# A change to a kernel

A Trainium2 kernel in Tile. Each change is traced through the code before it is run; then its result is given, and at the end why.

## The inputs

From the reference program:

~~~python
D_MODEL = 1024
BATCH = 1
SEQ = 2048
DEPTH = 1
CHUNK = 64
D_S5 = D_MODEL // 2
D_RWKV = D_MODEL - D_S5
S5_GROUP = 16
S5_GROUPS = D_S5 // S5_GROUP
S5_STATE = 64
RWKV_HEAD = 64
RWKV_HEADS = D_RWKV // RWKV_HEAD
W_RANK = 64
A_RANK = 64
G_RANK = 128
N_RW_COLS = 3 * D_RWKV + W_RANK + A_RANK + G_RANK
N_PROJ = D_S5 + N_RW_COLS
D_FF = 4 * D_MODEL
RMS_EPS = 1e-6
GN_EPS = 64e-5
DT_MIN = 1e-3
DT_MAX = 1e-1
kernel_name = "hymba_s5_rwkv7_sandwich_block"
_first_inputs = setup_inputs
_narrow_inputs = setup_inputs
~~~

The reference program's inputs, by name, type and shape:

~~~text
x: float32 [1, 2048, 1024]
g_pre_mix: float32 [1, 1024]
w_in: float32 [1, 1024, 2304]
s5_lam_re: float32 [1, 32, 64]
s5_lam_im: float32 [1, 32, 64]
s5_log_dt: float32 [1, 32]
s5_b_re: float32 [1, 32, 64, 16]
s5_b_im: float32 [1, 32, 64, 16]
s5_c_re: float32 [1, 32, 16, 64]
s5_c_im: float32 [1, 32, 16, 64]
s5_d: float32 [1, 512]
s5_w_glu: float32 [1, 512, 512]
s5_b_glu: float32 [1, 512]
rw_mu: float32 [1, 1792]
rw_w0: float32 [1, 512]
rw_w_up: float32 [1, 64, 512]
rw_a0: float32 [1, 512]
rw_a_up: float32 [1, 64, 512]
rw_g_up: float32 [1, 128, 512]
rw_k_k: float32 [1, 512]
rw_k_a: float32 [1, 512]
rw_r_k: float32 [1, 8, 64]
rw_gn_w: float32 [1, 512]
rw_gn_b: float32 [1, 512]
w_out: float32 [1, 1024, 1024]
g_post_mix: float32 [1, 1024]
g_pre_mlp: float32 [1, 1024]
w_ff_up: float32 [1, 1024, 4096]
w_ff_down: float32 [1, 4096, 1024]
g_post_mlp: float32 [1, 1024]
~~~

## The kernel

This version passes the check below. Parts that the changes do not touch are left out, as marked.

~~~python
import collections
import heapq
import math
from contextlib import ExitStack
import numpy as np
import concourse.bass as bass
import concourse.tile as tile
from concourse import mybir
F32 = mybir.dt.float32
F32R = mybir.dt.float32r
I32 = mybir.dt.int32
AF = mybir.ActivationFunctionType
# ... lines 13 to 16 left out
SEQ, DM, DFF = 2048, 1024, 4096
BLK = 512
# ... lines 19 to 30 left out
NPAR = _o
# ... lines 32 to 44 left out
def constants():
    c = np.zeros((128, NCON), np.float32)
    p = np.arange(128)
    def put(n, v):
        o, w = CO[n]
        c[:, o:o + w] = v
# ... lines 51 to 71 left out
class Engine:
    def __init__(self, chip, name, eng):
        self.chip, self.name, self.eng = chip, name, eng
    def __getattr__(self, op):
        def f(*args, **kw):
# ... lines 77 to 80 left out
            for k, v in kw.items():
                if isinstance(v, bass.AP):
                    (outs if k in ("out", "accum_out") else ins).append(v)
            if self.chip.peek is not None:
                self.chip.peek.append((self.name, outs, ins))
                return
            getattr(self.eng, op)(*args, **kw)
            self.chip.count(self.name, op, outs, ins, kw)
        return f
class Chip:
    def __init__(self, nc):
        self.nc, self.peek = nc, None
        self.free, self.ready, self.used = collections.defaultdict(float), {}, {}
        for n in ("tensor", "vector", "scalar", "gpsimd", "sync"):
# ... lines 95 to 100 stand in the diff
        if e == "tensor":
# ... lines 102 to 108 stand in the diff
            two = psum or op not in ("tensor_scalar", "tensor_copy", "memset")
            return 66 + (1.04 if two else 0.53) * n
        if e == "scalar":
            return (50 if psum else 93) + 0.835 * n + 90 * isinstance(kw.get("bias", kw.get("scale")), bass.AP)
        if e == "gpsimd":
            return 150.0 * n if kw.get("op") == ALU.pow else 70 + 2.26 * n
        return 470
    TICK, WARM = 10240 / 3, 3060
    def warm(self, t):
        return self.cols[int(t / self.TICK) - 1] >= self.WARM
    def needy(self, margin):
        t = self.free["tensor"]
        k = int(t / self.TICK)
        need = (self.WARM - self.cols[k]) * (0.42 if self.cols[k - 1] >= self.WARM else 0.84)
# ... lines 123 to 142 left out
    def count(self, e, op, outs, ins, kw):
# ... lines 144 to 156 left out
        end = self.pe(t, d, op, outs, ins, kw) if e == "tensor" else t + d
        self.free[e] = end
        if e == "sync":
            n = outs[0].nbytes
            self.dma = max(self.dma, t + 1150) + (n() if callable(n) else n) / 357
            end = self.dma + 780
# ... lines 163 to 167 left out
        if e != "sync":
            self.last = max(self.last, end)
# ... lines 170 to 174 left out
OFFSETS = {'s5_tables': -42, 's5_params': -636, 'norms': 352, 'inputs': -39, 'finals': 189, 'rwouts': -897, 'substitutes': -68, 'dense': -786, 'posts': -468, 'hns': 688, 's5_lane': 899, 'chains': -22, 'zfirst': 166, 'inverses': 214, 's5_setup': 208, 'toks': 77, 'gramss': -173}
class K:
    def __init__(self, tc, a, out):
        self.tc, self.nc, self.a, self.out = tc, Chip(tc.nc), a, out
        self.ctx = ExitStack()
        self.eq, self.done, self.closed, self.slots = [], {}, set(), {}
        self.kept = [[self.w_loads(), 0.0, 5.3, None], [self.w_splits(), 0.0, 5.6, None]]
# ... lines 182 to 188 stand in the diff
            for e in self.eq:
                busy |= e[3] | e[4]
# ... lines 191 to 197 stand in the diff
        self.reuse(x, pool, ring, bufs)
        live.add(x.name)
        n = 1
        for d in shape[1:]:
            n *= d
        x = x[0:shape[0], 0:n]
        if len(shape) == 3:
            x = x.rearrange("p (a b) -> p a b", b=shape[2])
        return x
    def take(self, *shape):
        try:
            next(self.tt(*shape))
# ... lines 210 to 212 left out
    def close(self, *xs):
        for x in xs:
            self.closed.add(x.name)
    def t(self, pool, shape, tag, dt=F32, bufs=None):
        kw = {} if bufs is None else {"bufs": bufs}
        x = pool.tile(list(shape), dt, tag=tag, name=tag, **kw)
        self.reuse(x, pool, tag, bufs or pool.bufs)
        return x
# ... lines 221 to 225 left out
    def setup(self):
        nc, a = self.nc, self.a
        self.cp = self.pool("const")
        self.wp = self.pool("w", 3)
        self.ap = self.pool("act", 8)
        self.dr = self.pool("dram", space=DRAM)
# ... lines 232 to 236 left out
        par = self.t(self.cp, [128, NPAR], "par")
        self.par = lambda n, j=0: par[:, PCOL[n] + j:PCOL[n] + j + 1]
        self.parw = lambda n, w: par[:, PCOL[n]:PCOL[n] + w]
        self.loads = [(con, a["con"]), (par, a["par"])]
        self.rstd2 = self.t(self.cp, [128, 16], "rstd2")
        self.hT = self.t(self.dr, [DM, SEQ], "hT")
        self.yT = self.t(self.dr, [512, SEQ], "yT")
# ... lines 244 to 249 stand in the diff
        self.s5c = self.t(self.dr, [16, 128, 2, 256], "s5c")
        self.s5k = self.t(self.cp, [128, 7, 32], "s5k")
        self.s5d = self.t(self.cp, [16, 32], "s5d")
    def derived(self):
        nc, a = self.nc, self.a
        d = self.t(self.cp, [128, 40], "der")
        self.der = {}
        o, steps = 0, []
        for n, src, w, m, b in (("omu", "mu", 14, -1.0, 1.0), ("w0h", "w0", 4, 0.5, 0.0), ("a0h", "a0", 4, 0.5, 0.0),
                                ("kah", "ka", 4, 0.5, 0.0), ("ka1", "ka", 4, -0.5, 1.0), ("bgh", "bglu", 4, 0.5, 0.0)):
            self.der[n] = d[:, o:o + w]
            steps.append((self.der[n], self.parw(src, w), m, b))
            o += w
        raws = []
        for n in ("wa_up", "g_up"):
            raw = self.t(self.ep, [128, BLK], "xc_", bufs=2).rearrange("p (a b) -> p a b", b=128)
# ... lines 266 to 286 left out
    def later(self, f, flag=None, first=False):
# ... lines 288 to 295 left out
    def need(self, *flags):
        for flag in flags:
            if flag not in self.done or self.done[flag] > self.now:
                yield flag
    def fire(self, *flags):
        for flag in flags:
            self.done[flag] = self.nc.last
    def bank(self, tag, shape=(128, BLK), flag=None):
        ring, pool, n = self.banks[tag]
        while len(ring) == n and not self.done.get(ring[0], 1e12) <= self.now:
            yield ring[0]
        if len(ring) == n:
            ring.popleft()
        ring.append(flag)
        return self.t(pool, shape, tag)
# ... lines 311 to 314 left out
        for i, (f, flag, e, ins, outs, own, soon) in enumerate(self.eq):
# ... lines 316 to 330 left out
    def merge(self, streams):
# ... lines 332 to 334 left out
        while any(x not in self.kept for x in h) or self.eq:
# ... lines 336 to 340 left out
            if e and (x is None or e[0] <= x[1]):
                f, flag = self.eq[e[1]][:2]
# ... lines 343 to 380 left out
    def split(self, hi, lo, src, scale=None, eng=None):
        nc = self.nc
        if scale is None:
            nc.scalar.activation(out=hi, in_=src, func=AF.Copy)
            (eng or nc.vector).tensor_tensor(out=lo, in0=src, in1=hi.bitcast(F32), op=ALU.subtract)
        else:
            nc.scalar.activation(out=hi, in_=src, func=AF.Copy, scale=scale)
            nc.vector.scalar_tensor_tensor(out=lo, in0=src, scalar=scale, in1=hi.bitcast(F32),
                                           op0=ALU.mult, op1=ALU.subtract)
    def w_loads(self):
        for i, src in enumerate(self.wl):
            if i >= 3:
                yield from self.need(("ws", i - 3))
            raw = self.t(self.wp, [128, 4, 128], "raw")
# ... lines 395 to 398 left out
    def w_splits(self):
        for i in range(len(self.wl)):
# ... lines 401 to 403 left out
            raw = self.wraw.pop(i)
# ... lines 405 to 412 left out
    def product(self, ps, act, nw, flag=None, first=None):
        nc = self.nc
        for i in range(nw):
            yield from self.need(("ws", self.wi))
            whi, wlo = self.whl.pop(self.wi)
            for k in range(4):
# ... lines 419 to 424 left out
                nc.tensor.matmul(ps, lhsT=whi[:, k], rhs=x[1], start=False, stop=False)
                yield
                nc.tensor.matmul(ps, lhsT=wlo[:, k], rhs=x[0], start=False, stop=l)
                if flag:
                    self.fire(flag + (4 * i + k,))
                if k == 3:
                    self.fire(("wu", self.wi))
                    self.wi += 1
                yield
    def rstd(self, ss, out, n=DM, eps=RMS_EPS):
        nc = self.nc
        w = ss.shape[1]
# ... lines 437 to 443 stand in the diff
            dg = self.t(self.sm, [128, 128], "diag", bufs=2 if self.dyn else 1)
            nc.vector.tensor_scalar(out=dg, in0=self.ident, scalar1=r4[:, tt:tt + 1], scalar2=None, op0=ALU.mult)
# ... lines 446 to 452 stand in the diff
    def phase1(self, blocks=NB):
        nc, a = self.nc, self.a
        cx = ExitStack()
        with cx:
            self.sm = self.pool("small", 1, ctx=cx)
            self.ep = self.pool("elem", 1, ctx=cx)
            self.rings = {"t": (self.pool("tmp", TR, ctx=cx), TR, 520, set()), "s": (self.pool("s5", SR, ctx=cx), SR, 264, set())}
            self.up = self.pool("unit", 2, ctx=cx)
            self.pmm = self.pool("pmm", 2, PSUM, cx)
            self.pgr = self.pool("pgr", GR, PSUM, cx)
            self.ppo = self.pool("ppo", 1, PSUM, cx)
            self.pcu = self.pool("pcu", 2, PSUM, cx)
            p1 = self.p1 = self.pool("p1c", 1, ctx=cx)
# ... lines 466 to 479 left out
            order = []
# ... lines 481 to 486 left out
            self.xs = [self.take(128, BLK) for _ in range(8)]
            for k, x in enumerate(self.xs):
                nc.sync.dma_start(out=x, in_=a["xT"][k * 128:(k + 1) * 128, 0:BLK])
            for x, src in self.loads:
                nc.sync.dma_start(out=x, in_=src)
            for x in self.half + [self.g16, self.yc] + self.st:
                nc.gpsimd.memset(x, 0.0)
            two = lambda w, ms: [w[m][:, 4 * i:4 * i + 4] for m in ms for i in range(2)]
            self.wl = two(a["w_in"], order)
            glu = [a["w_glu"][m] for m in range(4)]
            out = two(a["w_out"], range(8))
            self.wl += out[1::2] * (NB - 1)
# ... lines 499 to 511 stand in the diff
            self.merge([self.derived(), self.chains(), self.norms(), self.inverses(), self.substitutes(), self.toks(), self.inputs(), self.gramss(), self.preps(), self.s5_params(), self.s5_setup(),
                        self.s5_tables(), self.s5_lane(0), self.s5_lane(1), self.s5_lane(2), self.s5_lane(3), self.rwouts(), self.zfirst()])
    def chains(self):
        for u in self.units:
            yield from self.chain(u)
# ... lines 517 to 531 left out
    def first(self):
        nc, a = self.nc, self.a
        xs = self.xs
        ss = yield from self.tt(128, BLK)
# ... lines 536 to 544 left out
        ps = yield from self.bank("gr", (128, 4, 2), ("x0", 0))
# ... lines 546 to 548 left out
        r4 = self.t(self.sm, [128, 4], "rstdx")
# ... lines 550 to 555 left out
        self.rb[0] = yield from self.bcast(r4, ("bc", 0))
# ... lines 557 to 577 left out
    def norm(self, b):
        nc, a = self.nc, self.a
        t0 = b * BLK
        ss = self.t(self.sm, [128, 8], "ssx")
        xs = {}
        def load(q):
            xs[q] = self.t(self.ep, [128, BLK], "xc_", bufs=2)
            r0 = t0 + (q // 2) * 128
            nc.sync.dma_start(out=xs[q], in_=a["x"][r0:r0 + 128, (q % 2) * 512:(q % 2) * 512 + 512])
# ... lines 587 to 594 left out
        r4 = self.t(self.sm, [128, 4], "rstdx")
# ... lines 596 to 599 left out
        self.rb[b] = yield from self.bcast(r4, ("bc", b))
    def act_split(self, b):
# ... lines 602 to 604 left out
        xs = {}
        def load(k):
            xs[k] = self.t(self.ep, [128, BLK], "xc_", bufs=2)
            nc.sync.dma_start(out=xs[k], in_=a["xT"][k * 128:(k + 1) * 128, t0:t0 + BLK])
# ... lines 609 to 624 left out
    def proj(self, flag, last=None, first=None):
        ps = yield from self.bank("mm", flag=flag)
        yield from self.product(ps, self.act, 2, last, first)
        return ps
    def shifted(self, ps, m, flag=None):
# ... lines 630 to 632 left out
        t1 = yield from self.tt(128, BLK)
# ... lines 634 to 647 left out
        mm, (whi, wlo) = self.nc.tensor.matmul, self.lora[n]
# ... lines 649 to 655 left out
        nc, L = self.nc, self.later
        yield from self.need(("in", self.ub, 0))
        self.act = self.nact
        ps = yield from self.proj(("xwa", self.ub), first=("in", self.ub))
# ... lines 660 to 668 left out
        ps = yield from self.proj(("xg0", self.ub))
# ... lines 670 to 690 left out
    def prep(self, u):
        nc, L = self.nc, self.later
        ep, up = self.ep, self.up
# ... lines 694 to 696 left out
        fl = lambda x: x.rearrange("p c t -> p (c t)")
# ... lines 698 to 756 left out
        def in_k():
# ... lines 758 to 760 left out
            sq = yield from self.tt(128, BLK)
# ... lines 762 to 772 left out
        def in_r():
            kr, be, kkr, sq, kn = out["k"]
# ... lines 775 to 779 left out
            rb = yield from self.tt(128, 8, 64)
# ... lines 781 to 801 left out
        def in_n():
            kr, be, kkr, sq, kn = out["k"]
            rk, rb = out["r"]
# ... lines 805 to 823 left out
    def grams(self, u):
        nc, L, up = self.nc, self.later, self.up
# ... lines 826 to 833 left out
        wr, lb, at = u["wr"], u["lb"], u["at"] = [], [], []
# ... lines 835 to 878 left out
        ps = yield from self.bank("gr", (128, 4, 2, 64), ("sv", s))
# ... lines 880 to 894 left out
        for bk in range(4):
# ... lines 896 to 913 left out
    def inverse(self, u):
        nc, ep, s = self.nc, self.ep, u["s"]
        yield from self.need(("yd", s))
        at, yd, yc, g16, half = u["at"], u["yd"], self.yc, self.g16, self.half[u["j"] % 2]
# ... lines 918 to 921 left out
        for bk in range(4):
# ... lines 923 to 928 left out
        def transpose(n):
            xc = self.t(ep, [128, 16, 32], "xc")
            nc.vector.transpose(out=xc[64:n].rearrange("p c t -> p (c t)"), in_=yc[64:n].rearrange("p c t -> p (c t)"))
            return xc
# ... lines 933 to 947 left out
        for bk in range(2):
# ... lines 949 to 968 left out
        for bk in range(2):
# ... lines 970 to 981 left out
    def chain(self, u):
# ... lines 983 to 991 left out
        for c in range(8):
# ... lines 993 to 996 left out
            ss = cu[0:64, 256:384].rearrange("p (h v) -> p h v", h=2)
            for h in range(2):
                nc.tensor.matmul(uo[:, h, :], lhsT=wr[q][:, h, i, :], rhs=sv[q][:, h, i, :], start=h == 0, stop=False,
                                 skip_group_check=True)
# ... lines 1001 to 1010 left out
            for h in range(2):
                nc.tensor.matmul(us[:, h, :], lhsT=yb[:, 8 * h + c, :], rhs=rs[:, h, :], start=False, stop=True,
                                 skip_group_check=True)
# ... lines 1014 to 1019 left out
            for h in range(2):
                nc.tensor.matmul(ss[:, h, :], lhsT=bet[q][:, i, 64 * h:64 * h + 64], rhs=sv[q][:, h, i, :], start=False, stop=True,
                                 skip_group_check=True)
# ... lines 1023 to 1057 left out
        ps = yield from self.bank("gr", flag=("gn", s))
# ... lines 1059 to 1072 left out
    def s5_params(self):
        nc, a, up = self.nc, self.a, self.up
# ... lines 1075 to 1079 left out
        R = [m.rearrange("p a b -> p (a b)")[:, 512 * i:512 * i + 512] for m, _ in self.lanes for i in range(2)]
# ... lines 1081 to 1090 left out
        def par(*gs):
            gs = list(gs)
            while gs:
                for g in list(gs):
                    try:
                        next(g)
                    except StopIteration:
                        gs.remove(g)
                yield
        def ts(out, x, s1, s2=None, op0=MUL, op1=ADD):
            v.tensor_scalar(out=out, in0=x, scalar1=s1, scalar2=s2, op0=op0, **({} if s2 is None else {"op1": op1}))
        def tt(out, x, y, op):
            v.tensor_tensor(out=out, in0=x, in1=y, op=op)
# ... lines 1104 to 1183 left out
        h2, ps, pc = W[2][:, 0:288], W[2][:, 288:576], W[2][:, 576:864]
# ... lines 1185 to 1213 left out
        put = lambda e, t: nc.sync.dma_start(out=pd[:, e], in_=t)
        def cmul(T, o, n, xr, xi, m):
            A, B = ([y[:, 0:32 * n].rearrange("p (g c) -> p g c", c=n) for y in m])
# ... lines 1217 to 1224 left out
        def factors():
# ... lines 1226 to 1249 left out
            x1, x2, t1, t2 = R[4:8]
# ... lines 1251 to 1458 left out
        ps = yield from self.bank("gr", (128, 2, 128), ("sv_", hf, p))
# ... lines 1460 to 1484 left out
        ps = yield from self.bank("gr", (128, 2, 128), ("sy", hf, p))
# ... lines 1486 to 1502 left out
    def rwouts(self):
        nc = self.nc
        yield from self.need(*(("act", self.blocks - 1, k) for k in range(8)))
        A = [(self.t(self.ap, [128, BLK], "ahi", F32R), self.t(self.ap, [128, BLK], "alo", F32R)) for _ in range(4)]
        L = self.later
        for b in range(NB - 1):
            yield from self.need(*(("yT", 4 * b + j) for j in range(4)))
            for k in range(4):
# ... lines 1511 to 1514 left out
                L(lambda y=y, hi=hi, lo=lo: nc.vector.tensor_tensor(out=lo, in0=y, in1=hi.bitcast(F32), op=ALU.subtract),
                  ("rwi", b, k))
                self.close(y)
            for m in range(8):
                ps = yield from self.bank("mm", flag=("rwo", b, m))
                yield from self.product(ps, A, 1, first=("rwi", b))
                o = yield from self.tt(128, BLK)
                L(lambda o=o, ps=ps: nc.scalar.copy(o, ps), ("rwo", b, m))
                L(lambda o=o, m=m, b=b: nc.sync.dma_start(out=self.mixT[b][128 * m:128 * m + 128], in_=o))
                self.close(o)
    def phase2(self):
        nc = self.nc
        cx = ExitStack()
# ... lines 1528 to 1545 stand in the diff
        return x, y
    def zfirst(self):
        self.zact, self.z2 = ([[] for _ in range(NB)] for _ in range(2))
        yield from self.need(*(("act", self.blocks - 1, k) for k in range(8)))
        yield from self.need(*(("s5h", i) for i in range(NL)))
        for k in range(4):
            hi, lo = (self.t(self.ap, [128, BLK], n, F32R) for n in ("ahi", "alo"))
            yield from self.zin(0, k, hi, lo)
    def s5in(self):
        for b in range(1, NB):
            if b >= 2:
                yield from self.need(("go", b - 2))
            for k in range(4):
                hi, lo = yield from self.hl()
                yield from self.zin(b, k, hi.bitcast(F32R), lo.bitcast(F32R))
    def zin(self, b, k, hi, lo):
        nc, L = self.nc, self.later
# ... lines 1563 to 1580 left out
    def rwin(self):
        nc, L = self.nc, self.later
        for b in (NB - 1,):
            yield from self.need(("oo", b - 2))
            for k in range(4):
                y = yield from self.tt(128, BLK)
                nc.sync.dma_start(out=y, in_=self.yT[128 * k:128 * k + 128, BLK * b:BLK * b + BLK])
                hi, lo = yield from self.hl()
                L(lambda y=y, hi=hi: nc.scalar.activation(out=hi.bitcast(F32R), in_=y, func=AF.Copy))
                L(lambda y=y, hi=hi, lo=lo: nc.gpsimd.tensor_tensor(out=lo.bitcast(F32R), in0=y, in1=hi, op=ALU.subtract),
                  ("rw", b, k))
                self.close(y)
                self.yact[b].append((hi, lo))
                yield
    def dense(self):
        yield from self.glu(0)
        for b in range(NB):
# ... lines 1598 to 1609 stand in the diff
        nc, L = self.nc, self.later
        yield from self.need(("z", b, 0))
        z2 = self.z2[b]
        if b == 0:
            for hi, lo in self.zact[0]:
                z = yield from self.tt(128, BLK)
                L(lambda z=z, hi=hi, lo=lo: nc.gpsimd.tensor_tensor(out=z, in0=hi.bitcast(F32), in1=lo.bitcast(F32), op=ALU.add))
                z2.append(z)
        f = 1.0 if b else 2.0
        out = []
        for m in range(4):
            ps = yield from self.bank("mm", flag=("glu", b, m))
            yield from self.product(ps, self.zact[b], 1, first=("z", b) if m == 0 else None)
# ... lines 1623 to 1641 left out
    def wout(self, b):
        nc, L = self.nc, self.later
        sq = yield from self.tt(128, BLK)
        ss = yield from self.tt(128, BLK)
# ... lines 1646 to 1671 left out
        ps = yield from self.bank("gr", (128, 4, 2), flag)
# ... lines 1673 to 1680 left out
    def posts(self):
        nc, L = self.nc, self.later
        for b in range(NB):
            cols = slice(BLK * b, BLK * b + BLK)
            yield from self.need(("mix", b, 7))
            xs = []
            for m in range(8):
                x = yield from self.tt(128, BLK)
                nc.sync.dma_start(out=x, in_=self.a["xT"][128 * m:128 * m + 128, cols])
                xs.append(x)
            ss = self.mixs[b]
            yield 600.0
            r4 = self.t(self.sm, [128, 4], "r4")
            yield from self.tsum(ss, ("ms", b), r4)
            rb = yield from self.bcast(r4, ("mb", b))
            sq = yield from self.hl()
            for m in range(8):
                x, h, q = xs[m], self.mix[b][m], ss if m == 0 else sq[m % 2]
                L(lambda h=h, m=m, rb=rb: nc.vector.scalar_tensor_tensor(out=h, in0=h, scalar=self.par("gpost", m), in1=rb,
                                                                  op0=ALU.mult, op1=ALU.mult))
                L(lambda h=h, x=x: nc.vector.tensor_tensor(out=h, in0=h, in1=x, op=ALU.add))
                L(lambda h=h, m=m, cols=cols: nc.sync.dma_start(out=self.hT[128 * m:128 * m + 128, cols], in_=h),
                  ("hw", b, m))
                L(lambda h=h, q=q: nc.scalar.activation(out=q, in_=h, func=AF.Square))
                self.close(x, h)
                if m:
                    L(lambda q=q, ss=ss: nc.vector.tensor_tensor(out=ss, in0=ss, in1=q, op=ALU.add),
                      ("hsum", b) if m == 7 else None)
            yield from self.need(("hsum", b))
            yield 600.0
# ... lines 1711 to 1856 stand in the diff
        k.setup()
        with tc.manual_schedule():
            k.phase1()
            k.phase2()
def host_inputs(I):
    I = {k: np.asarray(v) for k, v in I.items()}
    o = {}
    c = np.ascontiguousarray
    x = I["x"][0]
    o["x"] = c(x)
    o["xT"] = c(x.T)
    def tiles(w, nk):
        n = w.shape[1] // 128
        return c(w.reshape(nk, 128, n, 128).transpose(2, 1, 0, 3))
    o["w_in"] = tiles(I["w_in"][0], 8)
# ... lines 1872 to 1879 stand in the diff
    names = {"gpm": "g_pre_mix", "mu": "rw_mu", "w0": "rw_w0", "a0": "rw_a0", "kk": "rw_k_k", "ka": "rw_k_a",
             "rk": "rw_r_k", "gnw": "rw_gn_w", "gnb": "rw_gn_b", "bglu": "s5_b_glu", "gpost": "g_post_mix",
             "gpmlp": "g_pre_mlp", "gpostm": "g_post_mlp"}
    o["par"] = c(np.concatenate([cols(I[names[n]][0].reshape(-1)) for n in PCOL], 1))
    two = lambda x, y: np.concatenate([x, y], 0)
    lam = [I["s5_lam_re"][0].T, I["s5_lam_im"][0].T, np.broadcast_to(I["s5_log_dt"][0], (64, 32))]
    lam = np.stack(lam, 1)
    o["s5p"] = c(two(lam, lam))
    br, bi = (I["s5_b_" + n][0].transpose(1, 0, 2).reshape(64, 512) for n in ("re", "im"))
    cr, ci = (I["s5_c_" + n][0].transpose(2, 0, 1).reshape(64, 512) for n in ("re", "im"))
    o["s5b1"], o["s5b2"], o["s5c1"], o["s5c2"] = c(two(br, bi)), c(two(bi, br)), c(two(cr, ci)), c(two(ci, cr))
    o["s5d"] = c(I["s5_d"][0].reshape(32, 16).T)
# ... lines 1892 to 1908 left out
~~~

## The check

Each version is built for the chip and then run in the instruction-level simulator with its race detector on. The run must end, and the outputs must be finite and agree with the reference within bounds. A version can fail by a data race, a semaphore race, a deadlock, NaN or inf, wrong values, a read of memory that it has not written, or a refusal by the build. The simulator fills memory that was never written with NaN and refuses most reads of bytes that still belong to an earlier tile. Tile gives a tile its slot at its first write; tiles of one tag take their slots in the order in which the code first writes them, while other ready work may be reordered; a deadlock over slots is found when the kernel is built.

## Change 1, to the kernel above

~~~diff
--- before.py
+++ after.py
@@ -95,6 +95,7 @@
             setattr(self, n, Engine(self, n, getattr(nc, n)))
         self.old, self.dma = {}, 0.0
         self.last, self.cols = 0.0, collections.defaultdict(float)
+        self.pass_ = 0.42
     def price(self, e, op, outs, ins, kw):
         n = max(x.free_size() for x in outs[:1] + ins)
         psum = any(x.space == PSUM for x in ins)
@@ -102,7 +103,7 @@
             if op == "transpose":
                 return 0.84 * outs[0].free_size()
             n = kw["rhs"].free_size()
-            return 0.42 * n if kw["rhs"].dtype == F32R else 1.68 * max(n, kw["lhsT"].free_size())
+            return self.pass_ * n if kw["rhs"].dtype == F32R else 1.68 * max(n, kw["lhsT"].free_size())
         if e == "vector":
             if op == "reciprocal":
                 return 70 + 6.25 * n
@@ -182,7 +183,7 @@
     def pool(self, name, bufs=1, space=None, ctx=None):
         kw = {} if space is None else {"space": space}
         return (ctx or self.ctx).enter_context(self.tc.tile_pool(name=name, bufs=bufs, **kw))
-    def tt(self, *shape, ring="t"):
+    def tt(self, *shape, ring="t", spare=0):
         pool, bufs, width, live = self.rings[ring]
         while True:
             busy = set()
@@ -191,7 +192,7 @@
             for n in list(live):
                 if n in self.closed and n not in busy:
                     live.discard(n)
-            if len(live) < bufs:
+            if len(live) < bufs - spare:
                 break
             yield "poll"
         x = pool.tile([128, width], F32, tag=ring, name=ring)
@@ -244,6 +245,8 @@
         self.uT = self.t(self.dr, [512, 8, SEQ // 8], "uT")
         self.sT = self.t(self.dr, [512, 8, SEQ // 8], "sT")
         self.mixT = [self.t(self.dr, [DM, BLK], f"mixT{b}") for b in range(NB - 1)]
+        self.xT = [self.t(self.dr, [7, 4, 128, BLK], f"xT{i}") for i in range(2)]
+        self.fT = [self.t(self.dr, [16, 7, 128, BLK], f"fT{i}") for i in range(2)]
         self.pd = self.t(self.dr, [128, 9, 512], "pd")
         self.tz = [self.t(self.dr, [2, 128, 128], f"tz{i}") for i in range(4)]
         self.s5m = self.t(self.dr, [16, 128, 4, 256], "s5m")
@@ -437,7 +440,7 @@
         v = self.t(self.sm, [128, w], "rstd_v")
         nc.gpsimd.tensor_scalar(out=v, in0=ss, scalar1=1.0 / n, scalar2=eps, op0=ALU.mult, op1=ALU.add)
         nc.gpsimd.tensor_tensor(out=out, in0=v, in1=self.mhalf[:, 0:w], op=ALU.pow)
-    def bcast(self, r4, flag):
+    def bcast(self, r4, flag, o=None):
         nc = self.nc
         ps = yield from self.bank("gr", flag=flag)
         for tt in range(4):
@@ -446,7 +449,8 @@
             yield
             nc.tensor.matmul(ps[:, tt * 128:(tt + 1) * 128], lhsT=self.con("ones"), rhs=dg, start=True, stop=True)
         yield
-        o = self.t(self.sm, [128, 512], "rbc")
+        if o is None:
+            o = self.t(self.sm, [128, 512], "rbc")
         nc.scalar.copy(o, ps)
         self.fire(flag)
         return o
@@ -499,13 +503,9 @@
             self.wl += glu
             for b in range(NB):
                 self.wl += (glu + out[0::2] if b + 1 < NB else out)
-            for _ in range(2):
-                for fg in range(16):
-                    self.wl += two(a["w_up"], (2 * fg, 2 * fg + 1))
-                    if fg:
-                        self.wl += [a["w_down"][fg - 1, i] for i in range(4)]
-                self.wl += [a["w_down"][15, i] for i in range(4)]
-            self.wl += [a["w_down"][15, i] for i in range(4)]
+            up = [[w for m in (2 * fg, 2 * fg + 1) for w in two(a["w_up"], (m,))] for fg in range(16)]
+            down = [[a["w_down"][g, q, i] for i in range(4)] for g in range(8) for q in range(2)]
+            self.sets = up + up + down + down
             self.wi, self.wraw, self.whl = 0, {}, {}
             self.units = [dict(b=b, j=j, s=4 * b + j) for b in range(blocks) for j in range(4)]
             self.blocks = blocks
@@ -1528,18 +1528,20 @@
         with cx:
             self.sm = self.pool("small2", 2, ctx=cx)
             self.look, self.dyn = 40, True
-            self.rings = {"t": (self.pool("tmp2", 66, ctx=cx), 66, 512, set())}
+            self.rings = {"t": (self.pool("tmp2", 73, ctx=cx), 73, 512, set())}
             pmm = self.pool("pmm2", 6, PSUM, cx)
             pgr = self.pool("pgr2", 2, PSUM, cx)
             self.banks = {"mm": (collections.deque(), pmm, 6), "gr": (collections.deque(), pgr, 2)}
             self.mhalf = self.t(self.sm, [128, 8], "mhalf", bufs=1)
             nc.vector.memset(self.mhalf, -0.5)
+            nc.pass_ = 0.455
             self.yact, self.mix, self.mixs = ([[] for _ in range(NB)] for _ in range(3))
             self.hs = [None] * NB
-            self.hact = [{}, {}]
-            self.acc = [{}, {}]
-            self.fs = {}
-            self.merge([self.dense(), self.posts(), self.hns(), self.finals(), self.rwin(), self.s5in()])
+            self.acc, self.fs, self.ys = [{}, {}], {}, [{}, {}]
+            self.fraw, self.fop = {}, {}
+            self.plan()
+            self.merge([self.dense(), self.posts(), self.hns(), self.finals(), self.rwin(), self.s5in(),
+                        self.f_loads(), self.f_combine(), self.x_loads(), self.x_splits()])
     def hl(self):
         x = yield from self.tt(128, BLK)
         y = yield from self.tt(128, BLK)
@@ -1598,12 +1600,14 @@
             if b + 1 < NB:
                 yield from self.glu(b + 1)
             yield from self.wout(b)
+        self.wn = 0
         for hf in range(2):
             for fg in range(16):
                 yield from self.ffup(hf, fg)
-                if fg:
-                    yield from self.ffdown(hf, fg - 1)
-            yield from self.ffdown(hf, 15, ((0, 1),) if hf == 0 else ((0,), (1,)))
+        for hf in range(2):
+            for g in range(8):
+                for q in range(2):
+                    yield from self.ffdown(hf, g, q)
     def r(self, act):
         return [(x.bitcast(F32R), y.bitcast(F32R)) for x, y in act]
     def glu(self, b):
@@ -1711,146 +1715,324 @@
             yield from self.tsum(ss, ("hs", b), self.rstd2[:, 4 * b:4 * b + 4])
             self.close(ss, *sq)
             self.fire(("h", b))
+    SEQ = (("A11", "B11", "a"), ("S2", "T2", "b"), ("S3", "T3", "c"), ("S1", "T1", "d"),
+           ("A12", "B21", "a"), ("A22", "T4", "c"), ("S4", "B22", "d"))
+    NOPS, NFEED = 8, 21
     def hns(self):
         nc, L = self.nc, self.later
+        at = {b: i for i, (_, b, _) in enumerate(self.SEQ)}
         for hf in range(2):
+            rb = []
             for tb in range(2):
                 b = 2 * hf + tb
                 yield from self.need(("h", b))
+                o = yield from self.tt(128, BLK)
+                rb.append((yield from self.bcast(self.rstd2[:, 4 * b:4 * b + 4], ("hb", b), o)))
+            for k in range(4):
                 if hf:
-                    yield from self.need(("up", 0, 15))
-                rb = yield from self.bcast(self.rstd2[:, 4 * b:4 * b + 4], ("hb", b))
-                for k in range(8):
-                    yield from self.need(("hw", b, k))
-                    x = yield from self.tt(128, BLK)
-                    nc.sync.dma_start(out=x, in_=self.hT[128 * k:128 * k + 128, BLK * b:BLK * b + BLK])
-                    if tb:
-                        hi, lo = (y.bitcast(F32R) for y in (yield from self.hl()))
-                    else:
-                        hi, lo = (self.t(self.ap, [128, BLK], n, F32R) for n in ("ahi", "alo"))
-                    L(lambda x=x, k=k, rb=rb: nc.vector.scalar_tensor_tensor(out=x, in0=x, scalar=self.par("gpmlp", k),
-                                                                             in1=rb, op0=ALU.mult, op1=ALU.mult))
-                    L(lambda x=x, hi=hi: nc.scalar.activation(out=hi, in_=x, func=AF.Copy))
-                    L(lambda x=x, hi=hi, lo=lo: nc.vector.tensor_tensor(out=lo, in0=x, in1=hi.bitcast(F32), op=ALU.subtract),
-                      ("hn", hf, tb, k))
-                    self.close(x)
-                    self.hact[hf][tb, k] = (hi, lo)
+                    yield from self.need(("up", 0, 3 * k + 2))
+                x = []
+                for kk in (k, 4 + k):
+                    for tb in range(2):
+                        b = 2 * hf + tb
+                        yield from self.need(("hw", b, kk))
+                        y = yield from self.tt(128, BLK)
+                        nc.sync.dma_start(out=y, in_=self.hT[128 * kk:128 * kk + 128, BLK * b:BLK * b + BLK])
+                        L(lambda y=y, kk=kk, r=rb[tb]: nc.vector.scalar_tensor_tensor(
+                            out=y, in0=y, scalar=self.par("gpmlp", kk), in1=r, op0=ALU.mult, op1=ALU.mult))
+                        x.append(y)
+                yield from self.sums(x, lambda n: self.xT[hf][at[n], k], lambda n: ("xt", hf, at[n], k))
+                yield
+            self.close(*rb)
+    def sums(self, x, to, flag):
+        nc, L = self.nc, self.later
+        b11, b12, b21, b22 = x
+        put = lambda n, y: L(lambda: nc.sync.dma_start(out=to(n), in_=y), flag(n))
+        sub = lambda o, y, z: L(lambda: nc.vector.tensor_tensor(out=o, in0=y, in1=z, op=ALU.subtract))
+        put("B11", b11)
+        t1 = yield from self.tt(128, BLK)
+        sub(t1, b12, b11)
+        self.close(b11)
+        t2 = yield from self.tt(128, BLK)
+        sub(t2, b22, t1)
+        put("T2", t2)
+        sub(b12, b22, b12)
+        put("T3", b12)
+        self.close(b12)
+        put("T1", t1)
+        self.close(t1)
+        put("B21", b21)
+        t4 = yield from self.tt(128, BLK)
+        sub(t4, b21, t2)
+        self.close(b21, t2)
+        put("T4", t4)
+        self.close(t4)
+        put("B22", b22)
+        self.close(b22)
+    def plan(self):
+        f = self.feed = []
+        for hf in range(2):
+            for j in range(7):
+                for k in range(4):
+                    f.append((("xt", hf, j, k), self.xT[hf][j, k], ("xu", 0, j) if hf else None, ("x", hf, j, k), 4 * j + k < 8))
+        n = 0
+        for hf in range(2):
+            for g in range(8):
+                for j in range(7):
+                    for i in range(2):
+                        room = ("fu", n - self.NFEED) if n >= self.NFEED else ("xu", 1, min(6, n // 3))
+                        f.append((("ft", hf, 2 * g + i, j), self.fT[hf][2 * g + i, j], room, ("f", n), n % self.NFEED < 8))
+                        n += 1
+    def x_loads(self):
+        nc = self.nc
+        for i, (src, at, room, name, fixed) in enumerate(self.feed):
+            yield from self.need(src)
+            if room:
+                yield from self.need(room)
+            if i >= 6:
+                yield from self.need(("xs", i - 6))
+            if fixed:
+                hi, lo = (self.t(self.ap, [128, BLK], n, F32R) for n in ("ahi", "alo"))
+            else:
+                hi, lo = (y.bitcast(F32R) for y in (yield from self.hl()))
+            nc.sync.dma_start(out=lo.bitcast(F32), in_=at)
+            self.fraw[i] = (hi, lo)
+            self.fire(("xl", i))
+            yield
+    def x_splits(self):
+        nc = self.nc
+        for i, (_, _, _, name, _) in enumerate(self.feed):
+            yield from self.need(("xl", i))
+            hi, lo = self.fraw.pop(i)
+            yield lo
+            self.split(hi, lo, lo.bitcast(F32), eng=self.either())
+            self.fop[name] = (hi, lo)
+            self.fire(("xs", i), name)
+            yield
+    def either(self):
+        nc = self.nc
+        return nc.vector if nc.free["vector"] < nc.free["gpsimd"] + 300 else nc.gpsimd
+    def f_loads(self):
+        nc = self.nc
+        for i, s in enumerate(self.sets):
+            if i:
+                yield from self.need(("fc", i - 1))
+            x = {}
+            for n in ("A21", "A22", "A11", "A12"):
+                if n in ("A21", "A11"):
+                    if i == 0:
+                        yield from self.need(("ws", len(self.wl) - 1))
+                    x[n] = self.t(self.wp, [128, 4, 128], "raw")
+                else:
+                    x[n] = yield from self.tt(128, 4, 128)
+                nc.sync.dma_start(out=x[n], in_=s[("A11", "A12", "A21", "A22").index(n)])
+                self.fraw["w", i, n] = x[n]
+                self.fire(("fl", i, n))
+                yield
+    def f_combine(self):
+        nc = self.nc
+        yield from self.need(("wu", len(self.wl) - 1))
+        n = 0
+        for i in range(len(self.sets)):
+            x = {}
+            for b in ("A21", "A22", "A11", "A12"):
+                yield from self.need(("fl", i, b))
+                x[b] = self.fraw.pop(("w", i, b))
+                if b == "A22":
+                    x["S1"] = yield from self.tt(128, 4, 128)
+                    yield x["A21"]
+                    yield x["A22"]
+                    nc.vector.tensor_tensor(out=x["S1"], in0=x["A21"], in1=x["A22"], op=ALU.add)
                     yield
+                if b == "A11":
+                    break
+            for name, _, _ in self.SEQ:
+                if n >= self.NOPS:
+                    yield from self.need(("fwu", n - self.NOPS))
+                if n % self.NOPS < 3:
+                    hi, lo = (self.t(self.wp, [128, 4, 128], t, F32R) for t in ("whi", "wlo"))
+                else:
+                    hi = (yield from self.tt(128, 4, 128)).bitcast(F32R)
+                    lo = (yield from self.tt(128, 4, 128)).bitcast(F32R)
+                if name == "S2":
+                    x["S2"] = yield from self.tt(128, 4, 128)
+                    nc.vector.tensor_tensor(out=x["S2"], in0=x["S1"], in1=x["A11"], op=ALU.subtract)
+                    yield
+                elif name == "S3":
+                    x["S3"] = x["A21"]
+                    nc.vector.tensor_tensor(out=x["S3"], in0=x["A11"], in1=x["A21"], op=ALU.subtract)
+                    self.fire(("fc", i))
+                    yield
+                elif name == "A12":
+                    yield from self.need(("fl", i, "A12"))
+                    x["A12"] = self.fraw.pop(("w", i, "A12"))
+                elif name == "S4":
+                    x["S4"] = x["S2"]
+                    nc.vector.tensor_tensor(out=x["S4"], in0=x["A12"], in1=x["S2"], op=ALU.subtract)
+                    self.close(x["A12"])
+                    yield
+                src = x[name]
+                yield src
+                self.split(hi, lo, src, eng=self.either())
+                if name in ("S1", "A22", "S4"):
+                    self.close(src)
+                self.fop["w", n] = (hi, lo)
+                self.fire(("fw", n))
+                n += 1
+                yield
     def mms(self, ps, w, x, first, last):
         nc = self.nc
-        nc.tensor.matmul(ps, lhsT=w[0], rhs=x[0], start=first, stop=False)
-        yield
-        nc.tensor.matmul(ps, lhsT=w[0], rhs=x[1], start=False, stop=False)
-        yield
-        nc.tensor.matmul(ps, lhsT=w[1], rhs=x[0], start=False, stop=last)
-        yield
-    def weights(self):
-        yield from self.need(("ws", self.wi))
-        return self.whl.pop(self.wi)
-    def wdone(self):
-        self.fire(("wu", self.wi))
-        self.wi += 1
+        nc.tensor.matmul(ps, lhsT=w[0], rhs=x[0], start=first, stop=False, skip_group_check=True)
+        yield
+        nc.tensor.matmul(ps, lhsT=w[0], rhs=x[1], start=False, stop=False, skip_group_check=True)
+        yield
+        nc.tensor.matmul(ps, lhsT=w[1], rhs=x[0], start=False, stop=last, skip_group_check=True)
+        yield
+    def wpair(self, n):
+        yield from self.need(("fw", n))
+        return self.fop["w", n]
+    def wdone(self, n):
+        for x in self.fop.pop(("w", n)):
+            self.close(x)
+        self.fire(("fwu", n))
     def ffup(self, hf, fg):
         nc, L = self.nc, self.later
-        A = self.fa = getattr(self, "fa", {})
-        for m in range(2):
-            ps = []
-            for tb in range(2):
-                x = yield from self.bank("mm", flag=("up", hf, fg, m, tb))
-                ps.append(x)
-            for i in range(2):
-                w = yield from self.weights()
-                for tb in range(2):
-                    for k in range(4):
-                        kk = 4 * i + k
-                        if fg == 0 and m == 0:
-                            yield from self.need(("hn", hf, tb, kk))
-                        yield from self.mms(ps[tb], (w[0][:, k], w[1][:, k]), self.hact[hf][tb, kk], kk == 0, kk == 7)
-                self.wdone()
-            for tb in range(2):
+        s = 16 * hf + fg
+        bank, t = {}, {}
+        add = lambda o, y, p: nc.vector.tensor_tensor(out=o, in0=y, in1=p, op=ALU.add)
+        for j, (_, _, bn) in enumerate(self.SEQ):
+            if j < 4:
+                bank[bn] = yield from self.bank("mm", flag=("bk", s, bn))
+            else:
+                yield from self.need(("mid", s, bn))
+            ps = bank[bn]
+            w = yield from self.wpair(self.wn)
+            for k in range(4):
+                yield from self.need(("x", hf, j, k))
+                yield from self.mms(ps, (w[0][:, k], w[1][:, k]), self.fop["x", hf, j, k], j < 4 and k == 0, k == 3)
+            self.wdone(self.wn)
+            self.wn += 1
+            if fg == 15:
+                for k in range(4):
+                    x = self.fop.pop(("x", hf, j, k))
+                    if 4 * j + k >= 8:
+                        self.close(*x)
+                self.fire(("xu", hf, j))
+            if j == 0:
+                m = t["m"] = yield from self.tt(128, BLK)
+                L(lambda m=m, p=ps: nc.scalar.copy(m, p), ("mid", s, "a"))
+            elif j == 1:
+                L(lambda m=m, p=ps: add(m, m, p), ("bk", s, "b"))
+            elif j == 2:
+                u = t["u"] = yield from self.tt(128, BLK)
+                L(lambda u=u, m=m, p=ps: add(u, m, p), ("mid", s, "c"))
+            elif j == 3:
+                L(lambda u=u, p=ps: add(u, u, p), ("mid", s, "d"))
+                L(lambda u=u: nc.scalar.activation(out=u, in_=u, func=AF.Relu))
+                L(lambda u=u: nc.scalar.activation(out=u, in_=u, func=AF.Square))
+            else:
                 r = yield from self.tt(128, BLK)
-                s = yield from self.tt(128, BLK)
-                hi, lo = yield from self.hl()
-                L(lambda r=r, p=ps[tb]: nc.scalar.activation(out=r, in_=p, func=AF.Relu), ("up", hf, fg, m, tb))
-                L(lambda r=r, s=s: nc.gpsimd.tensor_tensor(out=s, in0=r, in1=r, op=ALU.mult))
-                L(lambda r=r, hi=hi: nc.scalar.activation(out=hi.bitcast(F32R), in_=r, func=AF.Square))
-                L(lambda s=s, hi=hi, lo=lo: nc.vector.tensor_tensor(out=lo.bitcast(F32R), in0=s, in1=hi, op=ALU.subtract),
-                  ("fa", hf, fg, m, tb))
-                self.close(r, s)
-                A[fg % 2, m, tb] = (hi.bitcast(F32R), lo.bitcast(F32R))
-        if fg == 15:
-            for (tb, _), x in self.hact[hf].items():
-                if tb:
-                    self.close(*x)
-            self.fire(("up", hf, 15))
-    def ffdown(self, hf, fg, order=((0, 1),)):
+                t[j] = r
+                if j == 4:
+                    L(lambda r=r, p=ps: nc.scalar.activation(out=r, in_=p, func=AF.Relu), ("bk", s, "a"))
+                else:
+                    L(lambda r=r, m=m, p=ps: add(r, m, p), ("bk", s, bn))
+                    L(lambda r=r: nc.scalar.activation(out=r, in_=r, func=AF.Relu))
+                L(lambda r=r: nc.scalar.activation(out=r, in_=r, func=AF.Square))
+        self.close(m)
+        self.fire(("up", hf, fg))
+        yield from self.sums((t[4], t[6], t[5], u), lambda n: self.fT[hf][fg, [y for _, y, _ in self.SEQ].index(n)],
+                             lambda n: ("ft", hf, fg, [y for _, y, _ in self.SEQ].index(n)))
+    def ffdown(self, hf, g, q):
         nc, L = self.nc, self.later
+        f0 = 14 * (8 * hf + g)
         acc = self.acc[hf]
-        for tbs in order:
-            for mp in range(4):
-                w = yield from self.weights()
-                for m in (2 * mp, 2 * mp + 1):
-                    for tb in tbs:
-                        yield from self.ffdown1(hf, fg, m, tb, [(w[0][:, i], w[1][:, i]) for i in (2 * (m % 2), 2 * (m % 2) + 1)])
-                self.wdone()
-        for m in range(2):
-            for tb in range(2):
-                self.close(*self.fa[fg % 2, m, tb])
-    def ffdown1(self, hf, fg, m, tb, w):
+        first, last = g == 0, g == 7
+        into = {0: "16", 1: "16", 2: "75", 3: "75", 4: "11", 5: "74", 6: "53"}
+        for e in range(2):
+            mp = 2 * q + e
+            s = (hf, g, mp)
+            bank = {}
+            for j, (_, _, bn) in enumerate(self.SEQ):
+                if j < 4:
+                    bank[bn] = yield from self.bank("mm", flag=("bk", s, bn))
+                else:
+                    yield from self.need(("mid", s, bn))
+                ps = bank[bn]
+                w = yield from self.wpair(self.wn + j)
+                for i in range(2):
+                    yield from self.need(("f", f0 + 2 * j + i))
+                    yield from self.mms(ps, (w[0][:, 2 * e + i], w[1][:, 2 * e + i]), self.fop["f", f0 + 2 * j + i],
+                                        j < 4 and i == 0, i == 1)
+                if mp == 3:
+                    for i in range(2):
+                        n = f0 + 2 * j + i
+                        x = self.fop.pop(("f", n))
+                        if n % self.NFEED >= 8:
+                            self.close(*x)
+                        self.fire(("fu", n))
+                if e:
+                    self.wdone(self.wn + j)
+                flag = ("mid" if j in (0, 2, 3) else "bk", s, bn)
+                if first and j not in (1, 3):
+                    a = acc[mp, into[j]] = yield from self.tt(128, BLK)
+                    L(lambda a=a, p=ps: nc.scalar.copy(a, p), flag)
+                else:
+                    a = acc[mp, into[j]]
+                    L(lambda a=a, p=ps: nc.vector.tensor_tensor(out=a, in0=a, in1=p, op=ALU.add), flag)
+                if last and j >= 3:
+                    if j != 4:
+                        b = acc[mp, "16"]
+                        L(lambda a=a, b=b: nc.vector.tensor_tensor(out=a, in0=a, in1=b, op=ALU.add))
+                    m, tb = {3: (1, 1), 4: (0, 0), 5: (1, 0), 6: (0, 1)}[j]
+                    yield from self.fsum(hf, 2 * mp + m, tb, a, mp == 3)
+            if last:
+                self.close(acc[mp, "16"])
+        self.wn += 7
+    def fsum(self, hf, m, tb, y, end):
         nc, L = self.nc, self.later
-        acc = self.acc[hf]
-        flag = ("dn", hf, fg, m, tb)
-        ps = yield from self.bank("mm", flag=flag)
-        for k in range(2):
-            if m == 0:
-                yield from self.need(("fa", hf, fg, k, tb))
-            yield from self.mms(ps, w[k], self.fa[fg % 2, k, tb], k == 0, k == 1)
-        if fg == 0:
-            a = acc[m, tb] = yield from self.tt(128, BLK)
-            L(lambda: nc.scalar.copy(a, ps), flag)
+        self.ys[hf][m, tb] = y
+        ss = self.fs.get((hf, tb))
+        sq = yield from self.tt(128, BLK)
+        L(lambda: nc.scalar.activation(out=sq, in_=y, func=AF.Square))
+        if ss is None:
+            self.fs[hf, tb] = sq
         else:
-            a = acc[m, tb]
-            L(lambda: nc.vector.tensor_tensor(out=a, in0=a, in1=ps, op=ALU.add), flag)
-        if fg == 15:
-            if m == 0:
-                self.fs[hf, tb] = yield from self.tt(128, BLK)
-            ss = self.fs[hf, tb]
-            sq = ss
-            if m:
-                sq = yield from self.tt(128, BLK)
-            L(lambda: nc.scalar.activation(out=sq, in_=a, func=AF.Square))
-            if m:
-                L(lambda: nc.vector.tensor_tensor(out=ss, in0=ss, in1=sq, op=ALU.add), ("fs", hf, tb) if m == 7 else None, True)
-                self.close(sq)
+            end = end and m == 7 - tb
+            L(lambda: nc.vector.tensor_tensor(out=ss, in0=ss, in1=sq, op=ALU.add), ("fs", hf, tb) if end else None, True)
+            self.close(sq)
     def finals(self):
         nc, L = self.nc, self.later
         for hf in range(2):
             for tb in range(2):
                 b = 2 * hf + tb
                 cols = slice(BLK * b, BLK * b + BLK)
-                yield from self.need(("up", hf, 15))
-                xs = []
-                for m in range(8):
-                    x = yield from self.tt(128, BLK)
-                    nc.sync.dma_start(out=x, in_=self.hT[128 * m:128 * m + 128, cols])
-                    xs.append(x)
+                xs = {}
+                def load(m):
+                    xs[m] = yield from self.tt(128, BLK)
+                    nc.sync.dma_start(out=xs[m], in_=self.hT[128 * m:128 * m + 128, cols])
+                yield from self.need(("f", 14 * (8 * hf + 8) - 1))
+                ahead = 8 if hf else 3
+                for m in range(ahead):
+                    yield from load(m)
                 yield from self.need(("fs", hf, tb))
                 ss = self.fs[hf, tb]
-                last = hf and tb
-                if not last:
+                if not hf:
                     yield 600.0
                 r4 = self.t(self.sm, [128, 4], "r4")
                 yield from self.tsum(ss, ("fm", b), r4)
                 self.close(ss)
                 rb = yield from self.bcast(r4, ("fb", b))
                 for m in range(8):
-                    x, y = xs[m], self.acc[hf][m, tb]
+                    x, y = xs[m], self.ys[hf][m, tb]
                     L(lambda y=y, m=m, rb=rb: nc.vector.scalar_tensor_tensor(out=y, in0=y, scalar=self.par("gpostm", m), in1=rb,
                                                                              op0=ALU.mult, op1=ALU.mult))
                     e = nc.gpsimd if m % 2 else nc.vector
                     L(lambda y=y, x=x, e=e: e.tensor_tensor(out=y, in0=y, in1=x, op=ALU.add))
                     L(lambda y=y, m=m, cols=cols: nc.sync.dma_start(out=self.out[128 * m:128 * m + 128, cols], in_=y))
                     self.close(x, y)
+                    if m + ahead < 8:
+                        yield from load(m + ahead)
 def layer(tc, args, out):
     k = K(tc, args, out)
     with k.ctx:
@@ -1872,8 +2054,8 @@
     o["w_glu"] = tiles(I["s5_w_glu"][0], 4)
     o["w_out"] = tiles(I["w_out"][0], 8)
     o["w_up"] = tiles(I["w_ff_up"][0], 8)
-    w = I["w_ff_down"][0].reshape(16, 2, 128, 4, 2, 128)
-    o["w_down"] = c(w.transpose(0, 3, 2, 4, 1, 5)).reshape(16, 4, 128, 4, 128)
+    w = I["w_ff_down"][0].reshape(8, 2, 2, 128, 2, 2, 2, 128)
+    o["w_down"] = c(w.transpose(0, 4, 6, 2, 3, 5, 1, 7)).reshape(8, 2, 4, 128, 4, 128)
     o["wa_up"] = c(np.concatenate([I["rw_w_up"][0], I["rw_a_up"][0]], 0))
     o["g_up"] = c(I["rw_g_up"][0])
     cols = lambda v: v.reshape(-1, 128).T
~~~

### Trace

1. Hunks in order.
   - `pass_` changes a price only.
   - `tt` gains `spare=0`.
   - New DRAM tiles `xT[2]` of shape [7,4,128,512] and `fT[2]` of shape [16,7,128,512].
   - `bcast` takes an output tile.
   - Feed-forward weights move from `wl` to `sets`, four quarter blocks each.
   - `phase2`: ring "t" goes from 66 to 73 slots of 2 KiB, with four new streams.
   - `dense`: all ups come first, then all downs.
   - `hns` and `sums` write seven right-hand combinations to `xT`.
   - `plan`, `x_loads` and `x_splits` read them back.
   - `f_loads` and `f_combine` build the left-hand combinations in "raw", "whi", "wlo" and ring slots.
   - `ffup` and `ffdown` use four banks a, b, c, d for seven products.
   - `finals` reads `ys`.
   - `w_down` is repacked on the host.

2. Does the class attribute `SEQ` shadow 2048? Methods do not look names up in class scope, so `[512, SEQ]` inside `setup` still finds the module value. `DM, SEQ` for `hT` is likewise 2048.

3. Algebra of the up pass. `S1=A21+A22`, `S2=S1-A11`, `S3=A11-A21`, `S4=A12-S2`. In `sums`: T1=B12-B11, T2=B22-T1, T3=B22-B12, T4=B21-T2.
   - m = A11B11 + S2T2, and u = m + S3T3 + S1T1 = C22.
   - Bank a then adds A12B21, giving C11.
   - Bank c then adds A22T4, and m + c = C21.
   - Bank d then adds S4B22, and m + d = C12.
   - `(t[4], t[6], t[5], u)` is (C11, C12, C21, C22), the order that `sums` unpacks.

4. Is it safe to continue an accumulation after the bank is read? Banks a, c and d start with `j < 4 and k == 0`, and j=4, 5, 6 pass first=False. Each bank belongs to one group only, so no other `first_mm` clears its bits. The Trainium skill's PSUM page allows a synchronised read in mid-group. The code waits on `("mid", s, bn)` and Tile orders the accesses on the bank.

5. Down pass. The host reshape splits rows as (g,i,r,p) and columns as (q,e,c,128). The transpose gives (g,q,c,r,p,e,i,128), so block 2c+r is A11, A12, A21, A22, and `2 * e + i` is the inner slice.
   - `f0 = 14 * (8 * hf + g)` plus 2j+i equals the running n in `plan`.
   - "16"+"75" = C22, "11" = C11, "16"+"74" = C21 and "16"+"53" = C12, with the matching (m, tb) table.
   - For mp=3 the last tb 0 call is m=7 at j=5, and the last tb 1 call is m=6 at j=6. Both satisfy `m == 7 - tb`.

6. Fixed slots. `x_loads` takes "ahi"/"alo" for 4j+k<8, which is eight pairs in a pool of 8. In the second half each waits on `("xu", 0, j)`. For n=0..7 of the f feed the room is ("xu",1,n//3): n=3 waits for 1 and n=6 for 2, never earlier than the owning j (0 for n<4, 1 for n<8). Weight ops hold "whi" for n%8<3, three slots, and op n waits on fwu n-8. These are consistent.

7. Operands. `split` reads `lo.bitcast(F32)` on scalar into `hi`, then vector or gpsimd rewrites `lo` in place from SBUF operands only. GpSimd never gets a PSUM operand, since every `add` with `ps` is on vector. These are legal.

8. Space. Ring 73·2048 = 149504, "act" 32768 and "w" 18432 bytes sum to 200704. The constants are left out in part, so no total can be formed.

9. Deferred closures. `Engine.f` with `peek` set records the operands and returns without issuing. `merge` later fetches `f, flag = self.eq[e[1]][:2]`, so a function given to `later` is evaluated again at issue. The lambdas in `sums` need their captured values unchanged until then. `put` is `L(lambda: nc.sync.dma_start(out=to(n), in_=y), flag(n))`. Here `n` and `y` are parameters of `put` and stay fixed, and `flag(n)` is evaluated at once. `to(n)` is evaluated again at issue.

10. What does `to` capture? In `ffup` it is `lambda n: self.fT[hf][fg, ...]`, where hf and fg are parameters of one generator call and do not change. In `hns` it is `lambda n: self.xT[hf][at[n], k]`, where `hf` and `k` are loop variables of the one long-lived `hns` frame. Python reads them when the lambda runs.

11. First trip, hf=0, k=0. Four `dma_start` loads of 262144 bytes are issued, each about 734 ns in the model plus 1150 and 780 ns of latency. Four multiplications are queued with `L`. `sums` queues B11, T2, T3, T1, B21, T4 and B22. With free slots `tt` does not yield, so the entire group is queued in one go. After it comes a bare `yield`, and the next resume sets k=1. T4's subtraction and both final puts were queued with no yield between them and that bare one unless a slot was lacking. They depend on loads that are still microseconds away in the model.

12. Could the queue drain before `hns` resumes? The selection is `if e and (x is None or e[0] <= x[1])`, which compares times. The lines around it are left out, but the bare yield names no tile or flag to wait for. The puts' inputs are later than the resume. So puts flagged ("xt",0,j,0) issue with k=1 or more and target `xT[0][j,1]` or beyond.

13. Middle and last trips. Puts of k=1 land in rows 2 or later. After k=3, `hf` becomes 1 while k stays 3, so the last group may go to `xT[1][j,3]`. Nothing ever rewrites `xT[0][j,0]` for a displaced put.

14. The reader. `plan` stored the AP `self.xT[hf][j, k]` eagerly, with the right k. `x_loads` waits on ("xt",0,0,0), which fires when the misplaced put issues, and then does `dma_start(out=lo.bitcast(F32), in_=at)` from `xT[0][0,0]`. Those DRAM bytes have no writer if the B11 put was displaced, and the same holds for the other j. The simulator holds NaN there, and the access is a read of never-written memory.

15. Remaining places. `fsum` and `ffdown` lambdas use parameters or defaults. `load(m)` in `finals` runs immediately and shares `xs` and `cols` of the current b. Its deferred lambdas bind by default arguments. Ring pressure in down is 26 feed, about 10 weight, about 6 source and 20 accumulator slots, under 73, with the hand-over between halves tight. It ranks below the closure fault.

16. Weighing. The algebra, banks and fixed slots hold. The one fault that the printed lines support is late binding of `k` and `hf` in the `hns` destination, which should leave blocks of `xT` unwritten before `x_loads` reads them. It depends only on `hns` resuming before the queue drains, which the load latency makes nearly unavoidable. The forecast is a read of unwritten memory, with NaN as the alternative name for the same event.

Verdict before the run: it reads memory that it has not written, or goes out of bounds (chance of passing: 15 in 100).

### Result

The version produced NaN or inf.

~~~text
NonfiniteError: xT0_76 has 65536 nan elements, 100%
~~~

## Trying a fix

Steps 10 to 14 of the trace found this fault. The message's xT0_76 is the tile of `self.xT[0]`, and 65536 elements are one [128, 512] block, all NaN: a block that `x_loads` reads while its put went elsewhere, since `to` reads `k` and `hf` of `hns` late.

~~~diff
--- before.py
+++ after.py
@@ -1742,5 +1742,5 @@
                             out=y, in0=y, scalar=self.par("gpmlp", kk), in1=r, op0=ALU.mult, op1=ALU.mult))
                         x.append(y)
-                yield from self.sums(x, lambda n: self.xT[hf][at[n], k], lambda n: ("xt", hf, at[n], k))
+                yield from self.sums(x, lambda n, hf=hf, k=k: self.xT[hf][at[n], k], lambda n: ("xt", hf, at[n], k))
                 yield
             self.close(*rb)
~~~

Binding `hf` and `k` as defaults keeps both values that the deferred put needs, so each of the 28 blocks per half gets its own writer. The flag lambda runs at once and is sound. No tile, slot or wait is added. The risk is a second fault hidden by the NaN: the tight handover of the 73 slots, flags that fire in the wrong order, or values in the down pass. Chance of passing: 77 in 100.

The patched version passed the check.

The pass confirms the late binding: one line changed, and the NaN is gone. The patch cures the fault, adds no order and gives up no part of the change. The other caller of `sums`, in `ffup`, needs no mending, since its `hf` and `fg` are parameters of one call. The hidden second fault that the forecast allowed for did not show in the simulator; the patched version was not run on a chip.

## Why change 1 failed

The deciding rule is Python's late binding, taken from the code: a lambda reads a variable of its enclosing frame when it runs, while a default argument is evaluated when the lambda is made. Before the change `hns` issued its `hT` load at once, and its queued lambdas bound `x=x, k=k, rb=rb`, so nothing that it queued read a loop variable late. A chip would be harmed too: the program itself stores to the wrong block and reads stale DRAM.

The trace in hindsight. The cause was right, and the result was named as its second wording: step 16 put a read of unwritten memory first, "with NaN as the alternative name", and the message reports NaN. Steps 9 and 10 decided it, setting the eager `flag(n)` against the late `to(n)`; steps 13 and 14 carried it to the unwritten block. Step 15 is imprecise on `fsum`: its lambdas also read the locals `sq` and `ss` late, which is harmless because neither is assigned again in that call. Step 12 rested on left-out lines of `merge`, as did step 14's claim that the flag fires at issue; the NaN block supports both. Recounted: 262144/357 is about 734, the space sum is 200704, and step 15's slots make 62 of 73. The patched version's pass also settles, for the simulator, the slot hand-over that step 15 called tight.

To carry over. When a change queues a lambda for later issue, check every variable it reaches, also through a second callable such as `to(n)`, for one that its frame may rebind before the lambda runs, such as a loop variable of a generator that resumes first; compare it with what the flag and the reader bound early.
